# A change to a kernel

A Trainium2 kernel in Tile. Each change is traced through the code before it is run; then its result is given, and at the end why.

## The inputs

From the reference program:

~~~python
D_MODEL = 2048
BATCH = 1
SEQ = 512
DEPTH = 1
CHUNK = 64
N_PREV = 8
N_BAND = N_PREV + 1
MEM_LEN = 256
HEAD_DIM = 128
W_A = 512
CONV_WIDTH = 3
H_B = 8
W_B = H_B * HEAD_DIM
H_M = 4
W_M = H_M * HEAD_DIM
N_BRANCH = 3
MAX_REL = 256
EPS = 1e-6
SPLIT_SIZES = (W_A, W_A, W_A, W_A,
               W_B, W_B, W_B, W_B,
               W_M, W_M,
               D_MODEL, D_MODEL, D_MODEL)
N_IN = sum(SPLIT_SIZES)
kernel_name = "hybrid_gated_conv_chunkattn_memory"
_drawn_inputs = setup_inputs
def setup_inputs(seed: int = 0) -> dict:
    key = jax.random.key(seed)
    ks = jax.random.split(key, 20)
    f32 = jnp.float32
    nrm = lambda k, shape, scale: jax.random.normal(k, shape, f32) * scale
    return {
        "x": nrm(ks[0], (BATCH, SEQ, D_MODEL), 1.0),
        "mem": nrm(ks[1], (BATCH, MEM_LEN, D_MODEL), 1.0),
        "norm_g": 1.0 + nrm(ks[2], (DEPTH, D_MODEL), 0.02),
        "w_in": nrm(ks[3], (DEPTH, D_MODEL, N_IN), D_MODEL ** -0.5),
        "b_gate": nrm(ks[4], (DEPTH, N_BRANCH, D_MODEL), 0.02),
        "conv_w": nrm(ks[5], (DEPTH, CONV_WIDTH, W_A), CONV_WIDTH ** -0.5),
        "q_norm_g": 1.0 + nrm(ks[6], (DEPTH, HEAD_DIM), 0.02),
        "k_norm_g": 1.0 + nrm(ks[7], (DEPTH, HEAD_DIM), 0.02),
        "rel_table": nrm(ks[8], (DEPTH, 2 * MAX_REL + 1, H_B), 0.5),
        "mem_norm_g": 1.0 + nrm(ks[9], (DEPTH, D_MODEL), 0.02),
        "w_mem_kv": nrm(ks[10], (DEPTH, D_MODEL, 2 * W_M), D_MODEL ** -0.5),
        "mq_norm_g": 1.0 + nrm(ks[11], (DEPTH, HEAD_DIM), 0.02),
        "mk_norm_g": 1.0 + nrm(ks[12], (DEPTH, HEAD_DIM), 0.02),
        "w_branch_a": nrm(ks[13], (DEPTH, W_A, D_MODEL), W_A ** -0.5),
        "w_branch_b": nrm(ks[14], (DEPTH, W_B, D_MODEL), W_B ** -0.5),
        "w_branch_m": nrm(ks[15], (DEPTH, W_M, D_MODEL), W_M ** -0.5),
        "w_out": nrm(ks[16], (DEPTH, D_MODEL, D_MODEL), (2.0 * DEPTH * D_MODEL) ** -0.5),
    }
def setup_inputs(seed=0):
    import zlib
    import numpy as np
    out = dict(_drawn_inputs(seed))
    spreads = {}
    factors = {'norm_g': 5.846,
     'b_gate': 8.0,
     'q_norm_g': 64.0,
     'k_norm_g': 64.0,
     'rel_table': 35.968,
     'mem_norm_g': 64.0,
     'mq_norm_g': 64.0,
     'mk_norm_g': 64.0}
    for name, (base, spread) in spreads.items():
        noise = np.random.default_rng([zlib.crc32(name.encode()), seed]).standard_normal(out[name].shape)
        drawn = base * np.exp(spread * noise) if base else spread * noise
        out[name] = __import__('jax').numpy.asarray(drawn.astype(out[name].dtype))
    for name, factor in factors.items():
        out[name] = (out[name] * factor).astype(out[name].dtype)
    return out
~~~

## The kernel

This version passes the check below.

~~~python
from contextlib import ExitStack
import numpy as np
import concourse.bass as bass
import concourse.tile as tile
from concourse import mybir
from concourse.masks import make_identity
from concourse._compat import with_exitstack
F32 = mybir.dt.float32
F32R = mybir.dt.float32r
BF16 = mybir.dt.bfloat16
AF = mybir.ActivationFunctionType
ALU = mybir.AluOpType
AX = mybir.AxisListType
PSUM = bass.MemoryType.PSUM
P = 128
D = 2048
S = 512
MEM = 256
NK = D // P
NT = S // P
NMT = MEM // P
DH = 128
HB = 8
HM = 4
KB = 2
EPS = 1e-6
NEG = -1.0e30
ZLEN = 639
A_B, A_C, A_X, A_Z = 0, 512, 1024, 1536
C_Q, C_K, C_V, C_BZ = 2048, 3072, 4096, 5120
C_MQ, C_MZ = 6144, 6656
G_A, G_B, G_M = 7168, 9216, 11264
@with_exitstack
def trunk_layer(ctx: ExitStack, tc, x, mem, gx, gm, w_in, w_kv, bg, cw, hg, relz, w_a, w_b, w_m, w_o, out):
    nc = tc.nc
    cst = ctx.enter_context(tc.tile_pool(name="cst", bufs=1))
    big = ctx.enter_context(tc.tile_pool(name="big", bufs=1))
    wst = ctx.enter_context(tc.tile_pool(name="wst", bufs=2))
    tmp = ctx.enter_context(tc.tile_pool(name="tmp", bufs=2))
    sml = ctx.enter_context(tc.tile_pool(name="sml", bufs=4))
    ps_mm = ctx.enter_context(tc.tile_pool(name="ps_mm", bufs=4, space=PSUM))
    ps_at = ctx.enter_context(tc.tile_pool(name="ps_at", bufs=1, space=PSUM))
    dram = ctx.enter_context(tc.tile_pool(name="dram", bufs=2, space=bass.MemoryType.DRAM))
    ident = cst.tile([P, P], F32, name="ident")
    make_identity(nc, ident)
    mhalf = cst.tile([P, 8], F32, name="mhalf")
    nc.vector.memset(mhalf, -0.5)
    gm_sb = cst.tile([P, NK], F32, name="gm_sb")
    gx_sb = cst.tile([P, NK], F32, name="gx_sb")
    bg_sb = cst.tile([P, 3, NK], F32, name="bg_sb")
    cw_sb = cst.tile([P, 3, 4], F32, name="cw_sb")
    hg_sb = cst.tile([P, 4], F32, name="hg_sb")
    def unit_tile(i, name, dtype=F32):
        return big.tile([P, 4, S], dtype, tag=f"u{i}", name=name)
    def rstd_of(ss, n, scale, name):
        v = sml.tile([P, n], F32, tag="rv", name=f"v_{name}")
        nc.vector.tensor_scalar(v, ss, scale, EPS, ALU.mult, ALU.add)
        r = sml.tile([P, n], F32, tag="rr", name=f"r_{name}")
        nc.gpsimd.tensor_tensor(r, v, mhalf[:, :n], op=ALU.pow)
        t = sml.tile([P, n], F32, tag="rt", name=f"t_{name}")
        nc.vector.tensor_mul(t, r, r)
        nc.vector.tensor_mul(t, t, v)
        nc.vector.tensor_scalar(t, t, -0.5, 1.5, ALU.mult, ALU.add)
        nc.vector.tensor_mul(r, r, t)
        return r
    def norm_tile(src, t, u, g_sb, put, name):
        xt = big.tile([P, D], F32, tag=f"u{u}", name=f"{name}{t}")
        nc.sync.dma_start(xt, src[t * P:(t + 1) * P, :])
        ss2 = sml.tile([P, 2], F32, tag="ss2", name=f"ss2_{name}{t}")
        for j in range(2):
            junk = tmp.tile([P, 1024], BF16, tag="hs", name=f"junk_{name}{t}_{j}", bufs=3)
            nc.scalar.activation(junk, xt[:, j * 1024:(j + 1) * 1024], AF.Square, accum_out=ss2[:, j:j + 1])
        ss = sml.tile([P, 1], F32, tag="ss", name=f"ss_{name}{t}")
        nc.vector.tensor_add(ss, ss2[:, 0:1], ss2[:, 1:2])
        r = rstd_of(ss, 1, 1.0 / D, f"{name}{t}")
        nc.vector.tensor_scalar_mul(xt, xt, r)
        for k4 in range(NK // 4):
            pt = ps_at.tile([P, S], F32, tag="Q", name=f"pt_{name}{t}_{k4}")
            for j in range(4):
                k = 4 * k4 + j
                nc.tensor.transpose(pt[:, j * P:(j + 1) * P], xt[:, k * P:(k + 1) * P], ident)
            hs = tmp.tile([P, 4, P], F32, tag="hs", name=f"hs_{name}{t}_{k4}", bufs=3)
            nc.vector.tensor_tensor(
                hs, pt.rearrange("p (j c) -> p j c", j=4),
                g_sb[:, 4 * k4:4 * k4 + 4].unsqueeze(2).broadcast_to([P, 4, P]), op=ALU.mult)
            hi, lo = put(k4, t)
            nc.scalar.copy(hi, hs)
            nc.gpsimd.tensor_tensor(lo, hs, hi.bitcast(F32), op=ALU.subtract)
    def load_w(slab, k0, name):
        raw = wst.tile([P, KB, 512], F32, tag="raw", name=f"raw_{name}_{k0}", bufs=3)
        nc.sync.dma_start(raw, slab[k0 * P:(k0 + KB) * P, :].rearrange("(k p) n -> p k n", p=P))
        hi = wst.tile([P, KB, 512], F32R, tag="whi", name=f"whi_{name}_{k0}")
        nc.scalar.copy(hi, raw)
        lo = wst.tile([P, KB, 512], F32R, tag="wlo", name=f"wlo_{name}_{k0}")
        nc.vector.tensor_tensor(lo, raw, hi.bitcast(F32), op=ALU.subtract)
        return hi, lo
    last_mm = [None]
    def unit(name, slab, nk, act, evac, chan=True, nc_out=4):
        pss = [None] * nc_out
        for k0 in range(0, nk, KB):
            whi, wlo = load_w(slab, k0, name)
            for c in range(nc_out):
                if k0 == 0:
                    pss[c] = ps_mm.tile([P, S], F32, tag="mm", name=f"ps_{name}_{c}")
                cs = slice(c * P, (c + 1) * P)
                for kk in range(KB):
                    k = k0 + kk
                    ahi, alo = act(k)
                    if chan:
                        ops = ((whi[:, kk, cs], ahi), (whi[:, kk, cs], alo), (wlo[:, kk, cs], ahi))
                    else:
                        ops = ((ahi[:, cs], whi[:, kk, :]), (ahi[:, cs], wlo[:, kk, :]), (alo[:, cs], whi[:, kk, :]))
                    for i, (l, r) in enumerate(ops):
                        ins = nc.tensor.matmul(pss[c], l, r, start=(k == 0 and i == 0), stop=(k == nk - 1 and i == 2))
                        if last_mm[0] is not None and k == 0 and i == 0 and c == 0:
                            tc.add_manual_dep(
                                ins.ins, last_mm[0],
                                mybir.DependencyInfo(mybir.DependencyClass.NoSync, mybir.DependencyReason.DATA),
                                reason="units in order")
                if k0 + KB == nk:
                    evac(c, pss[c])
            last_mm[0] = ins.ins.name
    def qk_evac(name, gcol, dst):
        def evac(c, ps):
            raw = tmp.tile([P, 4, DH], F32, tag="hs", name=f"raw_{name}{c}", bufs=3)
            nc.scalar.copy(raw, ps.rearrange("p (h d) -> p h d", h=4))
            sq = tmp.tile([P, 4, DH], F32, tag="sq", name=f"sq_{name}{c}", bufs=1)
            nc.gpsimd.tensor_tensor(sq, raw, raw, op=ALU.mult)
            ss = sml.tile([P, 4], F32, tag="ss4", name=f"ss_{name}{c}")
            nc.vector.tensor_reduce(ss, sq, axis=AX.X, op=ALU.add)
            r = rstd_of(ss, 4, 1.0 / DH, f"{name}{c}")
            nc.vector.tensor_tensor(raw, raw, r.unsqueeze(2).broadcast_to([P, 4, DH]), op=ALU.mult)
            pt = ps_at.tile([P, 4, P], F32, tag="Q", name=f"pq_{name}{c}")
            for h in range(4):
                nc.tensor.transpose(pt[:, h, :], raw[:, h, :], ident)
            nc.scalar.mul(dst[:, :, c * P:(c + 1) * P], pt, gcol)
        return evac
    def split_to(hi, lo, f):
        nc.scalar.copy(hi, f)
        nc.gpsimd.tensor_tensor(lo, f, hi.bitcast(F32), op=ALU.subtract)
    def silu_evac(name, dst):
        def evac(c, ps):
            sg = tmp.tile([P, S], F32, tag="sig", name=f"sl_{name}{c}", bufs=4)
            nc.scalar.activation(sg, ps, AF.Sigmoid)
            nc.vector.tensor_mul(dst[:, c, :], ps, sg)
        return evac
    def attend(name, qT, kT, v_of, nkeys, bias, gate, yhi, ylo):
        po = ps_at.tile([P, S], F32, tag="O", name=f"po_{name}")
        for t in range(NT):
            n = nkeys(t)
            psc = ps_at.tile([P, S], F32, tag="S", name=f"psc_{name}_{t}")
            nc.tensor.matmul(psc[:, :n], qT[:, t * P:(t + 1) * P], kT[:, :n], start=True, stop=True)
            p = tmp.tile([P, S], F32, tag="p", name=f"p_{name}_{t}")
            nm = sml.tile([P, 1], F32, tag="nm", name=f"nm_{name}_{t}")
            rs = sml.tile([P, 1], F32, tag="rs", name=f"rs_{name}_{t}")
            if bias is not None:
                nc.vector.tensor_tensor_reduce(p[:, :n], psc[:, :n], bias[:, S - n:], -1.0, 3.0e38, ALU.add, ALU.min, nm)
                nc.scalar.activation(p[:, :n], p[:, :n], AF.Exp, bias=nm, scale=-1.0, accum_out=rs)
            else:
                nc.vector.tensor_reduce(nm, psc[:, :n], axis=AX.X, op=ALU.max, negate=True)
                nc.scalar.activation(p[:, :n], psc[:, :n], AF.Exp, bias=nm, accum_out=rs)
            ri = sml.tile([P, 1], F32, tag="ri", name=f"ri_{name}_{t}")
            nc.vector.reciprocal(ri, rs)
            nc.vector.tensor_scalar_mul(p[:, :n], p[:, :n], ri)
            ptp = ps_at.tile([P, S], F32, tag="T", name=f"ptp_{name}_{t}")
            for kt in range(n // P):
                nc.tensor.transpose(ptp[:, kt * P:(kt + 1) * P], p[:, kt * P:(kt + 1) * P], ident)
            pT = tmp.tile([P, S], F32, tag="pT", name=f"pT_{name}_{t}")
            nc.scalar.copy(pT[:, :n], ptp[:, :n])
            for kt in range(n // P):
                nc.tensor.matmul(po[:, t * P:(t + 1) * P], v_of(kt), pT[:, kt * P:(kt + 1) * P],
                                 start=(kt == 0), stop=(kt == n // P - 1))
        yf = tmp.tile([P, S], F32, tag="yf", name=f"yf_{name}")
        nc.vector.tensor_mul(yf, po, gate)
        split_to(yhi, ylo, yf)
    nc.sync.dma_start(gm_sb, gm)
    mT = [unit_tile(i, f"memT{i}", F32R).rearrange("p a (b m) -> p (a b) m", m=MEM) for i in range(4)]
    def memT(k):
        return mT[k // 8][:, k % 8, :], mT[2 + k // 8][:, k % 8, :]
    def put_mem(k4, t):
        i, j = k4 // 2, (k4 % 2) * 4
        ts = slice(t * P, (t + 1) * P)
        return mT[i][:, j:j + 4, ts], mT[2 + i][:, j:j + 4, ts]
    for t in range(NMT):
        norm_tile(mem, t, 9 + t, gm_sb, put_mem, "mem")
    nc.sync.dma_start(gx_sb, gx)
    nc.sync.dma_start(hg_sb, hg)
    nc.sync.dma_start(bg_sb, bg)
    nc.sync.dma_start(cw_sb, cw)
    qg = cst.tile([P, 4], F32, name="qg")
    nc.vector.tensor_scalar_mul(qg, hg_sb, float(DH) ** -0.5)
    mkv = unit_tile(4, "mkv")
    mkT = mkv[:, 0:2, :].rearrange("p a (b m) -> p (a b) m", m=MEM)
    mv = mkv[:, 2:4, :]
    unit("mk", w_kv[:, 0:512], NK, memT, qk_evac("mk", hg_sb[:, 3:4], mkT), chan=False, nc_out=NMT)
    h_hi = big.tile([P, NK, S], F32R, tag="hh", name="h_hi")
    h_lo = big.tile([P, NK, S], F32R, tag="hl", name="h_lo")
    def put_h(k4, t):
        ts = slice(t * P, (t + 1) * P)
        return h_hi[:, 4 * k4:4 * k4 + 4, ts], h_lo[:, 4 * k4:4 * k4 + 4, ts]
    def hT(k):
        return h_hi[:, k, :], h_lo[:, k, :]
    for t in range(NT):
        norm_tile(x, t, 9 + t % 2, gx_sb, put_h, "x")
    unit("mv", w_kv[:, 512:1024], NK, memT, lambda c, ps: nc.scalar.copy(mv[:, c, :], ps), chan=False, nc_out=NMT)
    def slab(c0):
        return w_in[:, c0:c0 + 512]
    mq = unit_tile(5, "mq")
    smz = unit_tile(6, "smz")
    unit("mq", slab(C_MQ), NK, hT, qk_evac("mq", qg[:, 2:3], mq), chan=False)
    unit("mz", slab(C_MZ), NK, hT, silu_evac("mz", smz))
    ym_hi, ym_lo = unit_tile(7, "ym_hi", F32R), unit_tile(8, "ym_lo", F32R)
    for h in range(HM):
        attend(f"m{h}", mq[:, h, :], mkT[:, h, :], lambda kt, h=h: mv[:, kt, h * DH:(h + 1) * DH],
               lambda t: MEM, None, smz[:, h, :], ym_hi[:, h, :], ym_lo[:, h, :])
    yb = []
    for g in range(2):
        uq, uk, uv, uz, uh, ul = ((0, 1, 2, 3, 9, 10), (4, 5, 6, 0, 1, 2))[g]
        q_sb, k_sb, v_sb, sbz = (unit_tile(u, f"{n}{g}") for u, n in ((uq, "q"), (uk, "k"), (uv, "v"), (uz, "sbz")))
        unit(f"q{g}", slab(C_Q + 512 * g), NK, hT, qk_evac(f"q{g}", qg[:, 0:1], q_sb), chan=False)
        unit(f"k{g}", slab(C_K + 512 * g), NK, hT, qk_evac(f"k{g}", hg_sb[:, 1:2], k_sb), chan=False)
        unit(f"bz{g}", slab(C_BZ + 512 * g), NK, hT, silu_evac(f"bz{g}", sbz))
        unit(f"v{g}", slab(C_V + 512 * g), NK, hT, lambda c, ps, v=v_sb: nc.scalar.copy(v[:, c, :], ps), chan=False)
        yh, yl = unit_tile(uh, f"yb_hi{g}", F32R), unit_tile(ul, f"yb_lo{g}", F32R)
        yb.append((yh, yl))
        for j in range(4):
            h = 4 * g + j
            bias = tmp.tile([P, S], F32, tag="bias", name=f"bias{h}")
            skew = dram.tile([P, ZLEN], F32, tag="skew", name=f"skew{h}")
            nc.sync.dma_start(skew, relz[h:h + 1, :].broadcast_to([P, ZLEN]))
            nc.sync.dma_start(bias, bass.AP(tensor=skew.tensor, offset=skew.offset + 127, ap=[[ZLEN - 1, P], [1, S]]))
            nc.vector.memset(bias[0:64, S - 64:], NEG)
            attend(f"b{h}", q_sb[:, j, :], k_sb[:, j, :], lambda kt, j=j, v=v_sb: v[:, kt, j * DH:(j + 1) * DH],
                   lambda t: (t + 1) * P, bias, sbz[:, j, :], yh[:, j, :], yl[:, j, :])
    mg = [None] * 4
    def gate_and_branch(br, gi, gc, wbr, nk, act, first, fin):
        sigs = [None] * 4
        def gate_evac(c, ps):
            sigs[c] = tmp.tile([P, S], F32, tag="sig", name=f"sg_{br}_{gi}_{c}", bufs=4)
            j = 4 * gi + c
            bi = "abm".index(br)
            nc.scalar.activation(sigs[c], ps, AF.Sigmoid, bias=bg_sb[:, bi, j:j + 1])
        def branch_evac(c, ps):
            if first:
                nc.vector.tensor_mul(mg[gi][:, c, :], ps, sigs[c])
                return
            nc.vector.tensor_mul(sigs[c], ps, sigs[c])
            nc.gpsimd.tensor_tensor(mg[gi][:, c, :], mg[gi][:, c, :], sigs[c], op=ALU.add)
            if fin is not None:
                split_to(fin[0][:, c, :], fin[1][:, c, :], mg[gi][:, c, :])
        unit(f"g{br}{gi}", slab(gc + 512 * gi), NK, hT, gate_evac)
        unit(f"w{br}{gi}", wbr[:, 512 * gi:512 * (gi + 1)], nk, act, branch_evac)
    def act_b(k):
        return yb[k // 4][0][:, k % 4, :], yb[k // 4][1][:, k % 4, :]
    for gi in range(4):
        mg[gi] = unit_tile((3, 4, 5, 6)[gi], f"mg{gi}")
        gate_and_branch("b", gi, G_B, w_b, HB, act_b, True, None)
    saz = unit_tile(0, "saz")
    unit("az", slab(A_Z), NK, hT, silu_evac("az", saz))
    u_sb = unit_tile(1, "u_sb")
    unit("ac", slab(A_C), NK, hT, lambda c, ps: nc.scalar.copy(u_sb[:, c, :], ps))
    def conv_evac(c, ps):
        u = u_sb[:, c, :]
        nc.vector.tensor_mul(u, ps, u)
        y = tmp.tile([P, S], F32, tag="yf", name=f"cv{c}")
        nc.vector.tensor_scalar_mul(y, u, cw_sb[:, 2, c:c + 1])
        nc.vector.scalar_tensor_tensor(y[:, 1:], u[:, :S - 1], cw_sb[:, 1, c:c + 1], y[:, 1:], ALU.mult, ALU.add)
        nc.vector.scalar_tensor_tensor(y[:, 2:], u[:, :S - 2], cw_sb[:, 0, c:c + 1], y[:, 2:], ALU.mult, ALU.add)
        nc.gpsimd.tensor_tensor(saz[:, c, :], saz[:, c, :], y, op=ALU.mult)
    unit("ax", slab(A_X), NK, hT, conv_evac)
    ya_hi, ya_lo = unit_tile(9, "ya_hi", F32R), unit_tile(10, "ya_lo", F32R)
    def ab_evac(c, ps):
        y = tmp.tile([P, S], F32, tag="yf", name=f"ya{c}")
        nc.vector.tensor_mul(y, ps, saz[:, c, :])
        split_to(ya_hi[:, c, :], ya_lo[:, c, :], y)
    unit("ab", slab(A_B), NK, hT, ab_evac)
    for gi in range(4):
        gate_and_branch("a", gi, G_A, w_a, 4, lambda k: (ya_hi[:, k, :], ya_lo[:, k, :]), False, None)
    mh = []
    for gi in range(4):
        a, b = ((0, 1), (2, 9), (10, 3), (4, 5))[gi]
        mh.append((unit_tile(a, f"mh{gi}", F32R), unit_tile(b, f"ml{gi}", F32R)))
        gate_and_branch("m", gi, G_M, w_m, HM, lambda k: (ym_hi[:, k, :], ym_lo[:, k, :]), False, mh[gi])
    def act_o(k):
        return mh[k // 4][0][:, k % 4, :], mh[k // 4][1][:, k % 4, :]
    for n in range(4):
        ns = slice(512 * n, 512 * (n + 1))
        def o_evac(c, ps, ns=ns, n=n):
            xr = tmp.tile([P, S], F32, tag="hs", name=f"xr{n}_{c}", bufs=3)
            nc.sync.dma_start(xr, x[c * P:(c + 1) * P, ns])
            nc.vector.tensor_add(xr, xr, ps)
            nc.sync.dma_start(out[c * P:(c + 1) * P, ns], xr)
        unit(f"o{n}", w_o[:, ns], NK, act_o, o_evac, chan=False)
_cache = {}
def kernel(x, mem, norm_g, w_in, b_gate, conv_w, q_norm_g, k_norm_g, rel_table,
           mem_norm_g, w_mem_kv, mq_norm_g, mk_norm_g, w_branch_a, w_branch_b, w_branch_m, w_out):
    import concourse.bacc as bacc
    from concourse.bass_utils import run_bass_kernel_spmd as run
    def cols(v, n):
        return np.ascontiguousarray(np.asarray(v).reshape(n, P).T)
    rev = np.asarray(rel_table)[0, ::-1, :].T
    relz = np.concatenate([np.repeat(rev[:, :1], 255, axis=1), rev[:, :384]], axis=1)
    ins = {
        "x": np.asarray(x)[0],
        "mem": np.asarray(mem)[0],
        "gx": cols(norm_g, NK),
        "gm": cols(mem_norm_g, NK),
        "w_in": np.asarray(w_in)[0],
        "w_kv": np.asarray(w_mem_kv)[0],
        "bg": np.asarray(b_gate)[0].reshape(3, NK, P).transpose(2, 0, 1),
        "cw": np.asarray(conv_w)[0].reshape(3, 4, P).transpose(2, 0, 1),
        "hg": np.stack([np.asarray(g)[0] for g in (q_norm_g, k_norm_g, mq_norm_g, mk_norm_g)], axis=1),
        "relz": relz,
        "w_a": np.asarray(w_branch_a)[0],
        "w_b": np.asarray(w_branch_b)[0],
        "w_m": np.asarray(w_branch_m)[0],
        "w_o": np.asarray(w_out)[0],
    }
    nc = bacc.Bacc("TRN2", target_bir_lowering=False, num_devices=1, dynamic_dma_scratch_size=2048)
    arrays, args = {}, []
    for name, a in ins.items():
        a = np.ascontiguousarray(a)
        arrays[f"in_{name}"] = a
        args.append(nc.dram_tensor(f"in_{name}", a.shape, mybir.dt.from_np(a.dtype), kind="ExternalInput").ap())
    args.append(nc.dram_tensor("out_y", (S, D), F32, kind="ExternalOutput").ap())
    with tile.TileContext(nc) as tc:
        trunk_layer(tc, *args)
    r = run(nc, [arrays], core_ids=[0])
    return r.results[0]["out_y"].reshape(1, S, D)
~~~

## The check

Each version is built for the chip and then run in the instruction-level simulator with its race detector on. The run must end, and the outputs must be finite and agree with the reference within bounds. A version can fail by a data race, a semaphore race, a deadlock, NaN or inf, wrong values, a read of memory that it has not written, or a refusal by the build. The simulator fills memory that was never written with NaN and refuses most reads of bytes that still belong to an earlier tile. Tile gives a tile its slot at its first write; tiles of one tag take their slots in the order in which the code first writes them, while other ready work may be reordered; a deadlock over slots is found when the kernel is built.

## Change 1, to the kernel above

~~~diff
--- before.py
+++ after.py
@@ -63,66 +63,82 @@
         nc.vector.tensor_scalar(t, t, -0.5, 1.5, ALU.mult, ALU.add)
         nc.vector.tensor_mul(r, r, t)
         return r
-    def norm_tile(src, t, u, g_sb, put, name):
-        xt = big.tile([P, D], F32, tag=f"u{u}", name=f"{name}{t}")
-        nc.sync.dma_start(xt, src[t * P:(t + 1) * P, :])
-        ss2 = sml.tile([P, 2], F32, tag="ss2", name=f"ss2_{name}{t}")
-        for j in range(2):
-            junk = tmp.tile([P, 1024], BF16, tag="hs", name=f"junk_{name}{t}_{j}", bufs=3)
-            nc.scalar.activation(junk, xt[:, j * 1024:(j + 1) * 1024], AF.Square, accum_out=ss2[:, j:j + 1])
+    def norm_load(src, t, u, name):
+        xt = big.tile([P, 4, S], F32, tag=f"u{u}", name=f"{name}{t}")
+        for j in range(4):
+            nc.sync.dma_start(xt[:, j, :], src[t * P:(t + 1) * P, j * S:(j + 1) * S])
+        return xt
+    def norm_tile(xt, t, g_sb, put, name):
+        ss4 = sml.tile([P, 4], F32, tag="ss4", name=f"ss4_{name}{t}")
+        for j in range(4):
+            junk = tmp.tile([P, S], BF16, tag="sq", name=f"junk_{name}{t}_{j}", bufs=1)
+            nc.scalar.activation(junk, xt[:, j, :], AF.Square, accum_out=ss4[:, j:j + 1])
         ss = sml.tile([P, 1], F32, tag="ss", name=f"ss_{name}{t}")
-        nc.vector.tensor_add(ss, ss2[:, 0:1], ss2[:, 1:2])
+        nc.vector.tensor_reduce(ss, ss4, axis=AX.X, op=ALU.add)
         r = rstd_of(ss, 1, 1.0 / D, f"{name}{t}")
-        nc.vector.tensor_scalar_mul(xt, xt, r)
-        for k4 in range(NK // 4):
+        for k4 in range(4):
+            nc.vector.tensor_scalar_mul(xt[:, k4, :], xt[:, k4, :], r)
             pt = ps_at.tile([P, S], F32, tag="Q", name=f"pt_{name}{t}_{k4}")
             for j in range(4):
-                k = 4 * k4 + j
-                nc.tensor.transpose(pt[:, j * P:(j + 1) * P], xt[:, k * P:(k + 1) * P], ident)
-            hs = tmp.tile([P, 4, P], F32, tag="hs", name=f"hs_{name}{t}_{k4}", bufs=3)
+                nc.tensor.transpose(pt[:, j * P:(j + 1) * P], xt[:, k4, j * P:(j + 1) * P], ident)
+            hs = tmp.tile([P, 4, P], F32, tag="hs", name=f"hs_{name}{t}_{k4}", bufs=4)
             nc.vector.tensor_tensor(
                 hs, pt.rearrange("p (j c) -> p j c", j=4),
                 g_sb[:, 4 * k4:4 * k4 + 4].unsqueeze(2).broadcast_to([P, 4, P]), op=ALU.mult)
             hi, lo = put(k4, t)
             nc.scalar.copy(hi, hs)
             nc.gpsimd.tensor_tensor(lo, hs, hi.bitcast(F32), op=ALU.subtract)
-    def load_w(slab, k0, name):
+    def load_w(slab, k0, name, dst=None):
         raw = wst.tile([P, KB, 512], F32, tag="raw", name=f"raw_{name}_{k0}", bufs=3)
         nc.sync.dma_start(raw, slab[k0 * P:(k0 + KB) * P, :].rearrange("(k p) n -> p k n", p=P))
-        hi = wst.tile([P, KB, 512], F32R, tag="whi", name=f"whi_{name}_{k0}")
+        if dst is None:
+            hi = wst.tile([P, KB, 512], F32R, tag="whi", name=f"whi_{name}_{k0}")
+            lo = wst.tile([P, KB, 512], F32R, tag="wlo", name=f"wlo_{name}_{k0}")
+        else:
+            hi, lo = dst[:, 0:KB, :], dst[:, KB:2 * KB, :]
         nc.scalar.copy(hi, raw)
-        lo = wst.tile([P, KB, 512], F32R, tag="wlo", name=f"wlo_{name}_{k0}")
         nc.vector.tensor_tensor(lo, raw, hi.bitcast(F32), op=ALU.subtract)
         return hi, lo
-    last_mm = [None]
+    later = []
+    def tick():
+        for e in later:
+            e[0] -= 1
+        while later and later[0][0] <= 0:
+            later.pop(0)[1]()
+    def flush():
+        while later:
+            later.pop(0)[1]()
+    prev = [None]
+    order = mybir.DependencyInfo(mybir.DependencyClass.NoSync, mybir.DependencyReason.DATA)
+    def products(ps, c, k0, nk, w, act, chan):
+        whi, wlo = w
+        cs = slice(c * P, (c + 1) * P)
+        for kk in range(KB):
+            k = k0 + kk
+            ahi, alo = act(k)
+            if chan:
+                ops = ((whi[:, kk, cs], ahi), (whi[:, kk, cs], alo), (wlo[:, kk, cs], ahi))
+            else:
+                ops = ((ahi[:, cs], whi[:, kk, :]), (ahi[:, cs], wlo[:, kk, :]), (alo[:, cs], whi[:, kk, :]))
+            for i, (l, r) in enumerate(ops):
+                ins = nc.tensor.matmul(ps, l, r, start=(k == 0 and i == 0), stop=(k == nk - 1 and i == 2))
+                if i == 0 and kk == 0 and prev[0] is not None:
+                    tc.add_manual_dep(ins.ins, prev[0], order, reason="products in order")
+        prev[0] = ins.ins.name
+        tick()
     def unit(name, slab, nk, act, evac, chan=True, nc_out=4):
         pss = [None] * nc_out
         for k0 in range(0, nk, KB):
-            whi, wlo = load_w(slab, k0, name)
+            w = load_w(slab, k0, name)
             for c in range(nc_out):
                 if k0 == 0:
                     pss[c] = ps_mm.tile([P, S], F32, tag="mm", name=f"ps_{name}_{c}")
-                cs = slice(c * P, (c + 1) * P)
-                for kk in range(KB):
-                    k = k0 + kk
-                    ahi, alo = act(k)
-                    if chan:
-                        ops = ((whi[:, kk, cs], ahi), (whi[:, kk, cs], alo), (wlo[:, kk, cs], ahi))
-                    else:
-                        ops = ((ahi[:, cs], whi[:, kk, :]), (ahi[:, cs], wlo[:, kk, :]), (alo[:, cs], whi[:, kk, :]))
-                    for i, (l, r) in enumerate(ops):
-                        ins = nc.tensor.matmul(pss[c], l, r, start=(k == 0 and i == 0), stop=(k == nk - 1 and i == 2))
-                        if last_mm[0] is not None and k == 0 and i == 0 and c == 0:
-                            tc.add_manual_dep(
-                                ins.ins, last_mm[0],
-                                mybir.DependencyInfo(mybir.DependencyClass.NoSync, mybir.DependencyReason.DATA),
-                                reason="units in order")
+                products(pss[c], c, k0, nk, w, act, chan)
                 if k0 + KB == nk:
                     evac(c, pss[c])
-            last_mm[0] = ins.ins.name
     def qk_evac(name, gcol, dst):
         def evac(c, ps):
-            raw = tmp.tile([P, 4, DH], F32, tag="hs", name=f"raw_{name}{c}", bufs=3)
+            raw = tmp.tile([P, 4, DH], F32, tag="hs", name=f"raw_{name}{c}", bufs=4)
             nc.scalar.copy(raw, ps.rearrange("p (h d) -> p h d", h=4))
             sq = tmp.tile([P, 4, DH], F32, tag="sq", name=f"sq_{name}{c}", bufs=1)
             nc.gpsimd.tensor_tensor(sq, raw, raw, op=ALU.mult)
@@ -130,10 +146,12 @@
             nc.vector.tensor_reduce(ss, sq, axis=AX.X, op=ALU.add)
             r = rstd_of(ss, 4, 1.0 / DH, f"{name}{c}")
             nc.vector.tensor_tensor(raw, raw, r.unsqueeze(2).broadcast_to([P, 4, DH]), op=ALU.mult)
-            pt = ps_at.tile([P, 4, P], F32, tag="Q", name=f"pq_{name}{c}")
-            for h in range(4):
-                nc.tensor.transpose(pt[:, h, :], raw[:, h, :], ident)
-            nc.scalar.mul(dst[:, :, c * P:(c + 1) * P], pt, gcol)
+            def turn():
+                pt = ps_at.tile([P, 4, P], F32, tag="Q", name=f"pq_{name}{c}")
+                for h in range(4):
+                    nc.tensor.transpose(pt[:, h, :], raw[:, h, :], ident)
+                nc.scalar.mul(dst[:, :, c * P:(c + 1) * P], pt, gcol)
+            later.append([6, turn])
         return evac
     def split_to(hi, lo, f):
         nc.scalar.copy(hi, f)
@@ -173,26 +191,7 @@
         yf = tmp.tile([P, S], F32, tag="yf", name=f"yf_{name}")
         nc.vector.tensor_mul(yf, po, gate)
         split_to(yhi, ylo, yf)
-    nc.sync.dma_start(gm_sb, gm)
-    mT = [unit_tile(i, f"memT{i}", F32R).rearrange("p a (b m) -> p (a b) m", m=MEM) for i in range(4)]
-    def memT(k):
-        return mT[k // 8][:, k % 8, :], mT[2 + k // 8][:, k % 8, :]
-    def put_mem(k4, t):
-        i, j = k4 // 2, (k4 % 2) * 4
-        ts = slice(t * P, (t + 1) * P)
-        return mT[i][:, j:j + 4, ts], mT[2 + i][:, j:j + 4, ts]
-    for t in range(NMT):
-        norm_tile(mem, t, 9 + t, gm_sb, put_mem, "mem")
     nc.sync.dma_start(gx_sb, gx)
-    nc.sync.dma_start(hg_sb, hg)
-    nc.sync.dma_start(bg_sb, bg)
-    nc.sync.dma_start(cw_sb, cw)
-    qg = cst.tile([P, 4], F32, name="qg")
-    nc.vector.tensor_scalar_mul(qg, hg_sb, float(DH) ** -0.5)
-    mkv = unit_tile(4, "mkv")
-    mkT = mkv[:, 0:2, :].rearrange("p a (b m) -> p (a b) m", m=MEM)
-    mv = mkv[:, 2:4, :]
-    unit("mk", w_kv[:, 0:512], NK, memT, qk_evac("mk", hg_sb[:, 3:4], mkT), chan=False, nc_out=NMT)
     h_hi = big.tile([P, NK, S], F32R, tag="hh", name="h_hi")
     h_lo = big.tile([P, NK, S], F32R, tag="hl", name="h_lo")
     def put_h(k4, t):
@@ -200,27 +199,44 @@
         return h_hi[:, 4 * k4:4 * k4 + 4, ts], h_lo[:, 4 * k4:4 * k4 + 4, ts]
     def hT(k):
         return h_hi[:, k, :], h_lo[:, k, :]
-    for t in range(NT):
-        norm_tile(x, t, 9 + t % 2, gx_sb, put_h, "x")
-    unit("mv", w_kv[:, 512:1024], NK, memT, lambda c, ps: nc.scalar.copy(mv[:, c, :], ps), chan=False, nc_out=NMT)
     def slab(c0):
         return w_in[:, c0:c0 + 512]
-    mq = unit_tile(5, "mq")
-    smz = unit_tile(6, "smz")
-    unit("mq", slab(C_MQ), NK, hT, qk_evac("mq", qg[:, 2:3], mq), chan=False)
-    unit("mz", slab(C_MZ), NK, hT, silu_evac("mz", smz))
-    ym_hi, ym_lo = unit_tile(7, "ym_hi", F32R), unit_tile(8, "ym_lo", F32R)
-    for h in range(HM):
-        attend(f"m{h}", mq[:, h, :], mkT[:, h, :], lambda kt, h=h: mv[:, kt, h * DH:(h + 1) * DH],
-               lambda t: MEM, None, smz[:, h, :], ym_hi[:, h, :], ym_lo[:, h, :])
+    xts = [norm_load(x, 0, 6, "x")]
+    norm_tile(xts[0], 0, gx_sb, put_h, "x")
+    w0 = []
+    for i in range(NK // KB):
+        dst = None if i < 2 else unit_tile(i - 2, f"w0_{i}", F32R)
+        w0.append(load_w(slab(C_V), i * KB, "v0", dst))
+        if i in (2, 4, 6):
+            t = i // 2
+            xts.append(norm_load(x, t, (6, 7, 8, 6)[t], "x"))
+            if t == 1:
+                nc.sync.dma_start(gm_sb, gm)
+                nc.sync.dma_start(hg_sb, hg)
+                nc.sync.dma_start(bg_sb, bg)
+                nc.sync.dma_start(cw_sb, cw)
+    qg = cst.tile([P, 4], F32, name="qg")
+    nc.vector.tensor_scalar_mul(qg, hg_sb, float(DH) ** -0.5)
+    v_sb = [unit_tile(9, "v0"), None]
+    for t in range(NT):
+        ps = ps_mm.tile([P, S], F32, tag="mm", name=f"ps_v0_{t}")
+        for i in range(NK // KB):
+            products(ps, t, i * KB, NK, w0[i], hT, False)
+            if i == 0 and t + 1 < NT:
+                norm_tile(xts[t + 1], t + 1, gx_sb, put_h, "x")
+        nc.scalar.copy(v_sb[0][:, t, :], ps)
     yb = []
-    for g in range(2):
-        uq, uk, uv, uz, uh, ul = ((0, 1, 2, 3, 9, 10), (4, 5, 6, 0, 1, 2))[g]
-        q_sb, k_sb, v_sb, sbz = (unit_tile(u, f"{n}{g}") for u, n in ((uq, "q"), (uk, "k"), (uv, "v"), (uz, "sbz")))
+    def band(g, uq, uk, uz, uh, ul, uv=None):
+        if uv is not None:
+            v_sb[g] = unit_tile(uv, f"v{g}")
+            unit(f"v{g}", slab(C_V + 512 * g), NK, hT, lambda c, ps: nc.scalar.copy(v_sb[g][:, c, :], ps), chan=False)
+        q_sb = unit_tile(uq, f"q{g}")
         unit(f"q{g}", slab(C_Q + 512 * g), NK, hT, qk_evac(f"q{g}", qg[:, 0:1], q_sb), chan=False)
+        k_sb = unit_tile(uk, f"k{g}")
         unit(f"k{g}", slab(C_K + 512 * g), NK, hT, qk_evac(f"k{g}", hg_sb[:, 1:2], k_sb), chan=False)
+        sbz = unit_tile(uz, f"sbz{g}")
         unit(f"bz{g}", slab(C_BZ + 512 * g), NK, hT, silu_evac(f"bz{g}", sbz))
-        unit(f"v{g}", slab(C_V + 512 * g), NK, hT, lambda c, ps, v=v_sb: nc.scalar.copy(v[:, c, :], ps), chan=False)
+        flush()
         yh, yl = unit_tile(uh, f"yb_hi{g}", F32R), unit_tile(ul, f"yb_lo{g}", F32R)
         yb.append((yh, yl))
         for j in range(4):
@@ -230,8 +246,39 @@
             nc.sync.dma_start(skew, relz[h:h + 1, :].broadcast_to([P, ZLEN]))
             nc.sync.dma_start(bias, bass.AP(tensor=skew.tensor, offset=skew.offset + 127, ap=[[ZLEN - 1, P], [1, S]]))
             nc.vector.memset(bias[0:64, S - 64:], NEG)
-            attend(f"b{h}", q_sb[:, j, :], k_sb[:, j, :], lambda kt, j=j, v=v_sb: v[:, kt, j * DH:(j + 1) * DH],
+            attend(f"b{h}", q_sb[:, j, :], k_sb[:, j, :], lambda kt, j=j: v_sb[g][:, kt, j * DH:(j + 1) * DH],
                    lambda t: (t + 1) * P, bias, sbz[:, j, :], yh[:, j, :], yl[:, j, :])
+    band(0, 0, 1, 2, 3, 4)
+    band(1, 6, 7, 8, 0, 1, uv=5)
+    mq = unit_tile(10, "mq")
+    unit("mq", slab(C_MQ), NK, hT, qk_evac("mq", qg[:, 2:3], mq), chan=False)
+    def put_mem(k4, t):
+        i, j = k4 // 2, (k4 % 2) * 4
+        ts = slice(t * P, (t + 1) * P)
+        return mT[i][:, j:j + 4, ts], mT[2 + i][:, j:j + 4, ts]
+    def memT(k):
+        return mT[k // 8][:, k % 8, :], mT[2 + k // 8][:, k % 8, :]
+    mts = [norm_load(mem, 0, 9, "mem")]
+    mT = [unit_tile(5 + i, f"memT{i}", F32R).rearrange("p a (b m) -> p (a b) m", m=MEM) for i in range(4)]
+    def mem_norm(t):
+        norm_tile(mts[t], t, gm_sb, put_mem, "mem")
+        if t + 1 < NMT:
+            mts.append(norm_load(mem, t + 1, 9, "mem"))
+    later.append([8, lambda: mem_norm(0)])
+    later.append([16, lambda: mem_norm(1)])
+    smz = unit_tile(2, "smz")
+    unit("mz", slab(C_MZ), NK, hT, silu_evac("mz", smz))
+    flush()
+    mkv = unit_tile(9, "mkv")
+    mkT = mkv[:, 0:2, :].rearrange("p a (b m) -> p (a b) m", m=MEM)
+    mv = mkv[:, 2:4, :]
+    unit("mk", w_kv[:, 0:512], NK, memT, qk_evac("mk", hg_sb[:, 3:4], mkT), chan=False, nc_out=NMT)
+    unit("mv", w_kv[:, 512:1024], NK, memT, lambda c, ps: nc.scalar.copy(mv[:, c, :], ps), chan=False, nc_out=NMT)
+    flush()
+    ym_hi, ym_lo = unit_tile(5, "ym_hi", F32R), unit_tile(6, "ym_lo", F32R)
+    for h in range(HM):
+        attend(f"m{h}", mq[:, h, :], mkT[:, h, :], lambda kt, h=h: mv[:, kt, h * DH:(h + 1) * DH],
+               lambda t: MEM, None, smz[:, h, :], ym_hi[:, h, :], ym_lo[:, h, :])
     mg = [None] * 4
     def gate_and_branch(br, gi, gc, wbr, nk, act, first, fin):
         sigs = [None] * 4
@@ -253,7 +300,7 @@
     def act_b(k):
         return yb[k // 4][0][:, k % 4, :], yb[k // 4][1][:, k % 4, :]
     for gi in range(4):
-        mg[gi] = unit_tile((3, 4, 5, 6)[gi], f"mg{gi}")
+        mg[gi] = unit_tile((7, 8, 9, 10)[gi], f"mg{gi}")
         gate_and_branch("b", gi, G_B, w_b, HB, act_b, True, None)
     saz = unit_tile(0, "saz")
     unit("az", slab(A_Z), NK, hT, silu_evac("az", saz))
@@ -268,7 +315,7 @@
         nc.vector.scalar_tensor_tensor(y[:, 2:], u[:, :S - 2], cw_sb[:, 0, c:c + 1], y[:, 2:], ALU.mult, ALU.add)
         nc.gpsimd.tensor_tensor(saz[:, c, :], saz[:, c, :], y, op=ALU.mult)
     unit("ax", slab(A_X), NK, hT, conv_evac)
-    ya_hi, ya_lo = unit_tile(9, "ya_hi", F32R), unit_tile(10, "ya_lo", F32R)
+    ya_hi, ya_lo = unit_tile(3, "ya_hi", F32R), unit_tile(4, "ya_lo", F32R)
     def ab_evac(c, ps):
         y = tmp.tile([P, S], F32, tag="yf", name=f"ya{c}")
         nc.vector.tensor_mul(y, ps, saz[:, c, :])
@@ -278,18 +325,18 @@
         gate_and_branch("a", gi, G_A, w_a, 4, lambda k: (ya_hi[:, k, :], ya_lo[:, k, :]), False, None)
     mh = []
     for gi in range(4):
-        a, b = ((0, 1), (2, 9), (10, 3), (4, 5))[gi]
+        a, b = ((0, 1), (2, 3), (4, 7), (8, 9))[gi]
         mh.append((unit_tile(a, f"mh{gi}", F32R), unit_tile(b, f"ml{gi}", F32R)))
         gate_and_branch("m", gi, G_M, w_m, HM, lambda k: (ym_hi[:, k, :], ym_lo[:, k, :]), False, mh[gi])
     def act_o(k):
         return mh[k // 4][0][:, k % 4, :], mh[k // 4][1][:, k % 4, :]
     for n in range(4):
         ns = slice(512 * n, 512 * (n + 1))
-        def o_evac(c, ps, ns=ns, n=n):
-            xr = tmp.tile([P, S], F32, tag="hs", name=f"xr{n}_{c}", bufs=3)
-            nc.sync.dma_start(xr, x[c * P:(c + 1) * P, ns])
-            nc.vector.tensor_add(xr, xr, ps)
-            nc.sync.dma_start(out[c * P:(c + 1) * P, ns], xr)
+        xr = unit_tile((6, 10)[n % 2], f"xr{n}")
+        nc.sync.dma_start(xr, x[:, ns].rearrange("(t p) n -> p t n", p=P))
+        def o_evac(c, ps, ns=ns, xr=xr):
+            nc.vector.tensor_add(xr[:, c, :], xr[:, c, :], ps)
+            nc.sync.dma_start(out[c * P:(c + 1) * P, ns], xr[:, c, :])
         unit(f"o{n}", w_o[:, ns], NK, act_o, o_evac, chan=False)
 _cache = {}
 def kernel(x, mem, norm_g, w_in, b_gate, conv_w, q_norm_g, k_norm_g, rel_table,
~~~

### Trace

1. The hunks, in order.
   - `norm_tile` splits into `norm_load` (`[P,4,S]`, four DMAs) and `norm_tile`. `ss2` becomes `ss4`, `junk` moves to tag `sq`, and `hs` goes to bufs=4.
   - `load_w` gains `dst`.
   - `later`/`tick`/`flush` are new, and `products` chains every matmul group through `prev`.
   - `qk_evac` defers its transposes (`turn`).
   - The mem work moves after the bands, and x is normalised first. Unit v0 is hand-written, with weights kept in u0–u5.
   - `band` replaces the g loop with new u tags. The mem norms are queued in `later`.
   - The tags of mg, ya, mh and xr change, and xr becomes one `[P,4,S]` tile.

2. `norm_tile`, t=0. The four DMAs fill `xt[:, j, :]`, 512 columns each, covering 2048. Four Square activations write `ss4[:, 0..3]`, then `tensor_reduce` reads all four. The Squares precede `tensor_scalar_mul(xt[:, k4, :], ...)` through r, so no square sees a scaled value. The transposes of `xt[:, k4, j*P:...]` are column block 4*k4+j, the old k. `junk` is 1 KiB in the 2 KiB `sq` slot, bufs=1 on both users. The identity and operand are SBUF and the result is PSUM, legal for TensorE. GpSimd only touches SBUF.

3. Who writes `gx_sb`, `gm_sb`, `hg_sb` before the first read? `nc.sync.dma_start(gx_sb, gx)` precedes norm 0. The other constants are loaded at i=2, t=1, ahead of `qg`. `gm_sb` is first read in `mem_norm(0)`. Closed.

4. Start-up slots. x0 is in u6. i=0,1 use whi/wlo (bufs=2, both held). i=2..7 use u0..u5. x1 is in u7 at i=2, x2 in u8 at i=4, x3 in u6 at i=6. Can x3 block the weight DMAs behind it for ever? It waits for x0's last reader, norm 0, which needs only gx and x0, both issued earlier. Raw has three buffers, each freed by its copy and subtract into resident storage. The dst halves `0:2` and `2:4` fit the `[P,4,512]` tile, and both are written before use.

5. The v0 loop. At t=0, i=0 the products read `h` columns 0–127, written by norm 0; then norm 1 is emitted. At t=1 the products read columns 128–255, after norm 1. At t=2, i=0, norm 3 follows, and t=3 emits none. `xts` has four entries. start is k==0 at i=0, stop k==15 at i=7, so each bank runs one group. Norm transposes write the Q bank, not an mm bank. The first new whi is in q0, after w0[0] and w0[1] were last read at t=3.

6. Deferred turns: do raw tiles run out? In q0's last pass, c=0 appends 6, and the next three products lower it to 3; the list is 3,4,5,6 at the end, with four `hs` slots held. In k0 the turns fire after products 3 to 6, while k0's own raws come at product 29 and later. k0's turns fire in bz0, and `flush()` runs before `attend`. Closed by bufs=4 and by that placement. The `turn` closure holds its own raw, c and dst. r is read before the turn, so `sml` slots are not held.

7. mq, then mem. After mq the list is 3,4,5,6, then 8 and 16 appended. `mz` has 8*4=32 products, so turns fire at 3–6, `mem_norm(0)` at 8, `mem_norm(1)` at 16. `mts` gains mem 1 inside the first call, before the second. mT is defined before either runs. `hs` is free of raws by product 6. Neither callback calls `products`, so `tick` does not recurse. mk reads memT only after the flush. mk's two turns enter as 5 and 6 and fire within mv's 16 products; a flush precedes the attends.

8. u-tag lives, by code order.
   - u0: w0, q0, yh1, saz, mh0. u1: w0, k0, yl1, u_sb, ml0.
   - u2: w0, sbz0, smz, mh1. u3: w0, yh0, ya_hi, ml1. u4: w0, yl0, ya_lo, mh2.
   - u5: w0, v1, memT0, ym_hi. u6: x0, x3, q1, memT1, ym_lo, xr0, xr2.
   - u7: x1, k1, memT2, mg0, ml2. u8: x2, sbz1, memT3, mg1, mh3.
   - u9: v0, mem0, mem1, mkv, mg2, ml3. u10: mq, mg3, xr1, xr3.

   Tight ones: ml2 takes u7 at m gi=2, and mg0 is last read at gi=0. ml3 takes u9 at gi=3, and mg2 ended at gi=2. xr1 takes u10 after mg3's split at gi=3. xr0 takes u6 after ym_lo's last product. yh1 takes u0 after band 0's attends read q0. Every first write follows the last read of the former tile in code.

9. Manual deps: does the denser chain make a cycle? Each edge points from a product's first matmul to the previous product's last, so all agree with code order, and step 8 shows code order feasible for slots. The ps_mm reuse (bufs=4) waits for an evac emitted before it. The NoSync edges are TensorE to TensorE; the Trainium skill says matmuls start and complete in program order.

10. PSUM: ps_mm 4 banks, Q, O, S, T one each, 8 of 8, unchanged. SBUF bytes per partition: cst 992; big 11*8192+65536=155648; wst 28672; tmp hs 8192, sq 2048, sig 8192, p, pT, yf, bias 4096 each, 34816; sml 8 tags*4*32=1024. Total 221152. The Trainium skill gives 224 KiB active, 229376; less the 2048 scratch that the kernel sets, 227328, leaving 6176. The old total was 219232 (hs 2048 less, ss2 128 more), so the growth is 1920.

11. Output. `x[:, ns].rearrange("(t p) n -> p t n", p=P)` puts partitions in dim 0 and row block c at `xr[:, c, :]`. One add per c, then its store; xr2 waits for xr0's stores on u6. Values: mg, conv and attention arithmetic are untouched; v0 uses the same three products per k, and chan=False matches the old call. yb order stays g=0, g=1 for `act_b`.

12. No fault came out. The riskiest access is the deferred read of `raw` in `turn`, with four `hs` slots full; the turns at products 3–6 of the next unit, before any new `hs` tile, close it. A pass is forecast, with residual doubt over allocator overhead and scheduler order.

Verdict before the run: it passes the check (chance of passing: 88 in 100).

### Result

The version passed the check.

## Why change 1 passed

A near version deadlocked:

~~~text
DeadlockException: Deadlock detected!
Tile mem1_3735 (needed by I-3736, InstDMACopy from kernel.py::69) is waiting for a slot of tag 'u9' of pool 'big' (bufs=1); all of that tag's slots are held by mem0_3666.
Tile pt_mem0_1_3706 (needed by I-3707, InstMatmult from kernel.py::83) is waiting for a slot of tag 'Q' of pool 'ps_at' (bufs=1); all of that tag's slots are held by pt_mem0_0_3696.
Tile hs_mem0_0_3701 (needed by I-3702, InstTensorTensor from kernel.py::85) is waiting for a slot of tag 'hs' of pool 'tmp' (bufs=4); all of that tag's slots are held by raw_mq0_3584, raw_mq1_3606, raw_mq2_3628, raw_mq3_3650.
[cut]
~~~

From that version to this one:

~~~diff
--- before.py
+++ after.py
@@ -261,9 +261,13 @@
     mts = [norm_load(mem, 0, 9, "mem")]
     mT = [unit_tile(5 + i, f"memT{i}", F32R).rearrange("p a (b m) -> p (a b) m", m=MEM) for i in range(4)]
-    norm_tile(mts[0], 0, gm_sb, put_mem, "mem")
-    mts.append(norm_load(mem, 1, 9, "mem"))
-    norm_tile(mts[1], 1, gm_sb, put_mem, "mem")
+    def mem_norm(t):
+        norm_tile(mts[t], t, gm_sb, put_mem, "mem")
+        if t + 1 < NMT:
+            mts.append(norm_load(mem, t + 1, 9, "mem"))
+    later.append([8, lambda: mem_norm(0)])
+    later.append([16, lambda: mem_norm(1)])
     smz = unit_tile(2, "smz")
     unit("mz", slab(C_MZ), NK, hT, silu_evac("mz", smz))
+    flush()
     mkv = unit_tile(9, "mkv")
     mkT = mkv[:, 0:2, :].rearrange("p a (b m) -> p (a b) m", m=MEM)
~~~

The easiest place to break was the `hs` tag after unit `mq`. `qk_evac` allocates a `raw` per c with `bufs=4`, and its release waits for `turn`, which `later.append([6, turn])` postpones. After `mq`, four raws hold all four slots and none of their turns has been emitted.

The near version called `norm_tile(mts[0], 0, ...)` right there. Its message shows the result: `hs_mem0_0` waits for a slot while `raw_mq0` to `raw_mq3` hold all four, and `pt_mem0_1` waits for the one `Q` slot, held by `pt_mem0_0`, whose reader writes that `hs` tile. The turns that would free the raws need `Q` tiles first written after the mem ones, so the cycle likely closes there; the cut lines do not show it. The `mem1` line is a consequence: `mem0` is not yet consumed.

Here `later.append([8, lambda: mem_norm(0)])` puts the norm behind the turns. The countdowns 3, 4, 5 and 6 fire in `mz` before 8 and 16, so each raw's transposes come before any new `hs` or `Q` tile of the norms. `mz` has 32 products, so both norms come before `mk`, and `flush()` ensures it.

The deciding rule, first writes of one tag in code order, comes from the check's statement of Tile; the message shows the held slots.

On a chip. No chip run of this version is shown, and a pass in the simulator leaves that open.

The trace in hindsight. The forecast was right. Steps 6 and 7 decided it: they counted four held `hs` slots, turns at products 3 to 6 and mem norms at 8 and 16, and step 7 states "`hs` is free of raws by product 6". Step 12 named that same place as the riskiest. The near version's deadlock confirms the danger.

The recounted totals agree: 221152 bytes with 32-byte rounding, 6176 left, growth 1920, eight PSUM banks.

The pass settles, for build and simulator, the doubts over allocator overhead and scheduler order. No step rested on left-out lines.

To carry over. When a change postpones the reader that releases tiles of a tag, count the slots held at each later first write of that tag, and where all are held, check that the postponed reader is emitted before it, along with the order on any other single-slot tag both use.
